# A change to a kernel

A Trainium2 kernel in Tile for eight cores. Each change is traced through the code before it is run; then its result is given, and at the end why.

## The reference

~~~python
import jax, jax.numpy as jnp
from jax import lax
import numpy as np
D_MODEL = 1024
BATCH = 1
SEQ = 1024
DEPTH = 1
CHUNK = 64
LEFT_CHUNKS = 8
BAND = (LEFT_CHUNKS + 1) * CHUNK
ATT_HEADS = 8
ATT_HEAD_DIM = 64
ATT_WIDTH = ATT_HEADS * ATT_HEAD_DIM
MAX_REL = 128
LRU_WIDTH = D_MODEL
LRU_BLOCKS = 16
LRU_BLOCK = LRU_WIDTH // LRU_BLOCKS
CONV_WIDTH = 4
LRU_C = 8.0
D_FF = 2816
N_SUB = 3
EPS = 1e-6
PROJ_SIZES = (ATT_WIDTH, ATT_WIDTH, ATT_WIDTH, LRU_WIDTH, LRU_WIDTH, D_MODEL, D_MODEL)
PROJ_WIDTH = sum(PROJ_SIZES)
kernel_name = "hybrid_chunked_attn_rglru_macaron_block"
def rmsnorm(x, g):
    xf = x.astype(jnp.float32)
    y = xf * lax.rsqrt(jnp.mean(xf * xf, axis=-1, keepdims=True) + EPS)
    return (y * g.astype(jnp.float32)).astype(x.dtype)
def modulate(h, shift, scale):
    return h * (1 + scale[:, None, :]) + shift[:, None, :]
def swiglu(h, w_gu, w_down):
    g, u = jnp.split(h @ w_gu, 2, axis=-1)
    return (jax.nn.silu(g) * u) @ w_down
def chunked_attention(q, k, v, rel_bias):
    b, s, _ = q.shape
    nc = s // CHUNK
    q = q.reshape(b, nc, CHUNK, ATT_HEADS, ATT_HEAD_DIM)
    k = k.reshape(b, nc, CHUNK, ATT_HEADS, ATT_HEAD_DIM)
    v = v.reshape(b, nc, CHUNK, ATT_HEADS, ATT_HEAD_DIM)
    pad = ((0, 0), (LEFT_CHUNKS, 0), (0, 0), (0, 0), (0, 0))
    kp, vp = jnp.pad(k, pad), jnp.pad(v, pad)
    kb = jnp.concatenate([kp[:, j:j + nc] for j in range(LEFT_CHUNKS + 1)], axis=2)
    vb = jnp.concatenate([vp[:, j:j + nc] for j in range(LEFT_CHUNKS + 1)], axis=2)
    scores = jnp.einsum('bnqhd,bnkhd->bhnqk', q, kb).astype(jnp.float32) * (ATT_HEAD_DIM ** -0.5)
    qi = jnp.arange(CHUNK)[:, None]
    kj = jnp.arange(BAND)[None, :]
    rel = jnp.clip(qi - kj + LEFT_CHUNKS * CHUNK, -MAX_REL, MAX_REL) + MAX_REL
    bias = rel_bias.astype(jnp.float32)[:, rel]
    scores = scores + bias[None, :, None, :, :]
    valid = (jnp.arange(nc)[:, None] - LEFT_CHUNKS + jnp.arange(BAND)[None, :] // CHUNK) >= 0
    scores = jnp.where(valid[None, None, :, None, :], scores, jnp.finfo(jnp.float32).min)
    p = jax.nn.softmax(scores, axis=-1).astype(v.dtype)
    out = jnp.einsum('bhnqk,bnkhd->bnqhd', p, vb)
    return out.reshape(b, s, ATT_WIDTH)
def causal_depthwise_conv(x, w, bias):
    rhs = w[:, None, :]
    y = lax.conv_general_dilated(x, rhs, window_strides=(1,), padding=[(CONV_WIDTH - 1, 0)],
                                 dimension_numbers=('NWC', 'WIO', 'NWC'),
                                 feature_group_count=x.shape[-1])
    return y + bias
def block_diag_linear(x, w, bias):
    b, s, _ = x.shape
    xb = x.reshape(b, s, LRU_BLOCKS, LRU_BLOCK)
    return jnp.einsum('bsnk,nkj->bsnj', xb, w).reshape(b, s, LRU_WIDTH) + bias
def rg_lru(x, w_a, b_a, w_x, b_x, lam):
    r = jax.nn.sigmoid(block_diag_linear(x, w_a, b_a).astype(jnp.float32))
    i = jax.nn.sigmoid(block_diag_linear(x, w_x, b_x).astype(jnp.float32))
    log_a = -LRU_C * r * jax.nn.softplus(-lam.astype(jnp.float32))
    a = jnp.exp(log_a)
    mult = jnp.sqrt(-jnp.expm1(2.0 * log_a))
    u = mult * (i * x.astype(jnp.float32))
    def combine(left, right):
        a1, b1 = left
        a2, b2 = right
        return a1 * a2, a2 * b1 + b2
    _, h = lax.associative_scan(combine, (a, u), axis=1)
    return h.astype(x.dtype)
def mixer(h, w_in, rel_bias, conv_w, conv_b, lru_wa, lru_ba, lru_wx, lru_bx, lru_lambda,
          w_att_o, w_rec_o, w_out):
    proj = h @ w_in
    idx = [int(v) for v in np.cumsum(PROJ_SIZES)[:-1]]
    q, k, v, xr, yr, g_att, g_rec = jnp.split(proj, idx, axis=-1)
    att = chunked_attention(q, k, v, rel_bias) @ w_att_o
    xr = causal_depthwise_conv(xr, conv_w, conv_b)
    rec = (rg_lru(xr, lru_wa, lru_ba, lru_wx, lru_bx, lru_lambda) * jax.nn.gelu(yr)) @ w_rec_o
    merged = jax.nn.sigmoid(g_att) * att + jax.nn.sigmoid(g_rec) * rec
    return merged @ w_out
def sandwich(x, fn, g_pre, g_post, shift, scale, gate, res_w):
    h = modulate(rmsnorm(x, g_pre), shift, scale)
    y = rmsnorm(fn(h), g_post)
    return x + res_w * gate[:, None, :] * y
def setup_float32(seed: int = 0) -> dict:
    key = jax.random.key(0)
    ks = jax.random.split(key, 24)
    L, D, F, W = DEPTH, D_MODEL, D_FF, LRU_WIDTH
    nrm = lambda k, shape, fan_in: jax.random.normal(k, shape, jnp.float32) * (fan_in ** -0.5)
    u = jax.random.uniform(ks[20], (L, W), jnp.float32, 0.9, 0.999)
    p = u ** (1.0 / LRU_C)
    lam = jnp.log(p) - jnp.log1p(-p)
    return {
        "x": jax.random.normal(ks[0], (BATCH, SEQ, D), jnp.float32),
        "c": jax.random.normal(ks[1], (BATCH, D), jnp.float32),
        "w_ada": nrm(ks[2], (L, D, N_SUB * 3 * D), D) * 0.5,
        "b_ada": 0.02 * jax.random.normal(ks[3], (L, N_SUB * 3 * D), jnp.float32),
        "norm_pre": 1.0 + 0.05 * jax.random.normal(ks[4], (L, N_SUB, D), jnp.float32),
        "norm_post": 1.0 + 0.05 * jax.random.normal(ks[5], (L, N_SUB, D), jnp.float32),
        "ffn1_w_gu": nrm(ks[6], (L, D, 2 * F), D),
        "ffn1_w_down": nrm(ks[7], (L, F, D), F),
        "w_in": nrm(ks[8], (L, D, PROJ_WIDTH), D),
        "rel_bias": 0.5 * jax.random.normal(ks[9], (L, ATT_HEADS, 2 * MAX_REL + 1), jnp.float32),
        "conv_w": nrm(ks[10], (L, CONV_WIDTH, W), CONV_WIDTH),
        "conv_b": 0.02 * jax.random.normal(ks[11], (L, W), jnp.float32),
        "lru_wa": nrm(ks[12], (L, LRU_BLOCKS, LRU_BLOCK, LRU_BLOCK), LRU_BLOCK),
        "lru_ba": 0.02 * jax.random.normal(ks[13], (L, W), jnp.float32),
        "lru_wx": nrm(ks[14], (L, LRU_BLOCKS, LRU_BLOCK, LRU_BLOCK), LRU_BLOCK),
        "lru_bx": 0.02 * jax.random.normal(ks[15], (L, W), jnp.float32),
        "lru_lambda": lam,
        "w_att_o": nrm(ks[16], (L, ATT_WIDTH, D), ATT_WIDTH),
        "w_rec_o": nrm(ks[17], (L, W, D), W),
        "w_out": nrm(ks[18], (L, D, D), D),
        "ffn2_w_gu": nrm(ks[19], (L, D, 2 * F), D),
        "ffn2_w_down": nrm(ks[21], (L, F, D), F),
    }
def reference_float32(x, c, w_ada, b_ada, norm_pre, norm_post, ffn1_w_gu, ffn1_w_down, w_in, rel_bias,
              conv_w, conv_b, lru_wa, lru_ba, lru_wx, lru_bx, lru_lambda, w_att_o, w_rec_o,
              w_out, ffn2_w_gu, ffn2_w_down):
    b = x.shape[0]
    c_act = jax.nn.silu(c)
    for l in range(DEPTH):
        mod = (c_act @ w_ada[l] + b_ada[l]).reshape(b, N_SUB, 3, D_MODEL)
        ffn1 = lambda h: swiglu(h, ffn1_w_gu[l], ffn1_w_down[l])
        mix = lambda h: mixer(h, w_in[l], rel_bias[l], conv_w[l], conv_b[l], lru_wa[l], lru_ba[l],
                              lru_wx[l], lru_bx[l], lru_lambda[l], w_att_o[l], w_rec_o[l], w_out[l])
        ffn2 = lambda h: swiglu(h, ffn2_w_gu[l], ffn2_w_down[l])
        x = sandwich(x, ffn1, norm_pre[l, 0], norm_post[l, 0], mod[:, 0, 0], mod[:, 0, 1], mod[:, 0, 2], 0.5)
        x = sandwich(x, mix, norm_pre[l, 1], norm_post[l, 1], mod[:, 1, 0], mod[:, 1, 1], mod[:, 1, 2], 1.0)
        x = sandwich(x, ffn2, norm_pre[l, 2], norm_post[l, 2], mod[:, 2, 0], mod[:, 2, 1], mod[:, 2, 2], 0.5)
    return x
_drawn_inputs = setup_float32
def setup_float32(seed=0):
    import zlib
    import numpy as np
    out = dict(_drawn_inputs(seed))
    spreads = {}
    factors = {'norm_post': 3.156, 'rel_bias': 3.193, 'conv_b': 3.043, 'lru_ba': 26.935, 'lru_bx': 8.0}
    for name, (base, spread) in spreads.items():
        noise = np.random.default_rng([zlib.crc32(name.encode()), seed]).standard_normal(out[name].shape)
        drawn = base * np.exp(spread * noise) if base else spread * noise
        out[name] = __import__('jax').numpy.asarray(drawn.astype(out[name].dtype))
    for name, factor in factors.items():
        out[name] = (out[name] * factor).astype(out[name].dtype)
    return out
def setup_inputs():
    return {k: jnp.asarray(v).astype(jnp.bfloat16) for k, v in setup_float32(0).items()}
def reference(**inputs):
    out = reference_float32(**{k: v.astype(jnp.float32) for k, v in inputs.items()})
    return jax.tree.map(lambda v: v.astype(jnp.bfloat16), out)
~~~

## The kernel

This version passes the check below.

~~~python
import concourse.bass as bass
from concourse import mybir
BF = mybir.dt.bfloat16
F32 = mybir.dt.float32
ACTF = mybir.ActivationFunctionType
ALU = mybir.AluOpType
AX = mybir.AxisListType
EIGHT = ("core_a", "core_b", "hbm")
D = 1024
DFF = 2816
FL = DFF // 8
EPS = 1e-6
NEG = -1.0e30
def input_shard_spec():
    return {
        "x": (None, EIGHT, None),
        "c": (None, EIGHT),
        "w_ada": (None, EIGHT, None),
        "rel_bias": (None, EIGHT, None),
        "conv_w": (None, None, EIGHT),
        "conv_b": (None, EIGHT),
        "lru_wa": (None, EIGHT, None, None),
        "lru_ba": (None, EIGHT),
        "lru_wx": (None, EIGHT, None, None),
        "lru_bx": (None, EIGHT),
        "lru_lambda": (None, EIGHT),
    }
def kernel(tc, ins, outs):
    nc = tc.nc
    out = outs[0]
    GROUP = [list(range(8))]
    pid = nc.sync.partition_id()
    from contextlib import ExitStack
    with ExitStack() as es:
        P = lambda name, bufs=1, **k: es.enter_context(tc.sbuf_pool(name=name, bufs=bufs, **k))
        dst = P("dst")
        cst = P("cst")
        wts = P("wts")
        reg = P("reg")
        work = P("work", 2)
        psum = es.enter_context(tc.psum_pool(name="mm", bufs=4))
        psum2 = es.enter_context(tc.psum_pool(name="mm2", bufs=2))
        es.enter_context(tc.manual_schedule(engines={mybir.EngineType.PE}))
        hta = dst.tile([128, 8, 8, 128], BF, name="hta")
        htb = dst.tile([128, 8, 8, 128], BF, name="htb")
        ract = dst.tile([128, 22, 128], BF, name="ract")
        rrec = dst.tile([128, 8, 128], BF, name="rrec")
        rg = dst.tile([128, 8, 256], BF, name="rg")
        ratt = dst.tile([128, 4, 128], BF, name="ratt")
        rmod0 = dst.tile([128, 8, 16], F32, name="rmod0")
        rmod1 = dst.tile([128, 8, 56], F32, name="rmod1")
        def after(dma, *insts):
            for i in insts:
                tc.add_manual_dep(dma.ins, i.ins.name, mybir.DependencyInfo(mybir.DependencyClass.Sync, mybir.DependencyReason.DATA),
                                  reason="load behind the exchange")
        def behind(inst, prev):
            tc.add_manual_dep(inst.ins, prev.ins.name, mybir.DependencyInfo(mybir.DependencyClass.NoSync, mybir.DependencyReason.DATA),
                              reason="issue order")
            return inst
        xb0 = cst.tile([128, 1024], BF, name="xb0")
        nc.sync.dma_start(out=xb0[:], in_=ins["x"][0])
        ccol = cst.tile([128, 1], BF, name="ccol")
        nc.scalar.dma_start(out=ccol[:], in_=ins["c"][0].rearrange("(p o) -> p o", o=1))
        rb = cst.tile([1, 257], BF, name="rb")
        rflip = cst.tile([128, 2], BF, name="rflip")
        ada = wts.tile([128, 9216], BF, name="ada", tag="A")
        nc.sync.dma_start(out=ada[:, 0:2048], in_=ins["w_ada"][0][:, 0:2048])
        vrow = cst.tile([128, 128], BF, name="vrow")
        nc.scalar.dma_start(out=vrow[0:72, :], in_=ins["b_ada"][0].rearrange("(j p) -> j p", p=128))
        nc.scalar.dma_start(out=vrow[72:96, :], in_=ins["norm_pre"][0].rearrange("s (j p) -> (s j) p", p=128))
        def load_gu(name):
            g = wts.tile([128, 8, FL], BF, name=name + "g", tag="wg")
            u = wts.tile([128, 8, FL], BF, name=name + "u", tag="wu")
            src = ins[name][0]
            d = nc.sync.dma_start(out=g[:], in_=src[:, bass.ds(pid * FL, FL)].rearrange("(k p) f -> p k f", p=128))
            second = lambda: nc.sync.dma_start(out=u[:], in_=src[:, bass.ds(pid * FL + DFF, FL)].rearrange("(k p) f -> p k f", p=128))
            return g, u, d, second
        def load_down(name, *behind):
            t = reg.tile([128, 22, 1024], BF, name=name, offset=0)
            src = ins[name][0].rearrange("(R t q) d -> t R q d", t=22, q=16)
            for a in range(22):
                after(nc.sync.dma_start(out=t[:, a, :], in_=src[a]), *behind)
            return t
        wg1, wu1, _, load_u1 = load_gu("ffn1_w_gu")
        nc.scalar.dma_start(out=vrow[96:120, :], in_=ins["norm_post"][0].rearrange("s (j p) -> (s j) p", p=128))
        vrow2 = cst.tile([8, 128], BF, name="vrow2")
        wina = wts.tile([128, 8, 384], BF, name="wina")
        winb = wts.tile([128, 8, 320], BF, name="winb")
        win = ins["w_in"][0]
        def load_win(dst_ap, base, n):
            d = nc.sync.dma_start(out=dst_ap, in_=win[:, bass.ds(pid * n + base, n)].rearrange("(k p) f -> p k f", p=128))
            after(d, lastac)
        def load_mixer():
            load_win(wina[:, :, 128:256], 1536, 128)
            load_win(wina[:, :, 0:64], 0, 64)
            load_win(wina[:, :, 64:128], 512, 64)
            load_win(wina[:, :, 256:384], 2560, 128)
            load_win(winb[:, :, 0:64], 1024, 64)
            load_win(winb[:, :, 64:192], 3584, 128)
            load_win(winb[:, :, 192:320], 4608, 128)
        ident = cst.tile([128, 128], BF, name="ident")
        anti = cst.tile([128, 128], BF, name="anti")
        halfi = cst.tile([128, 128], BF, name="halfi")
        ones = cst.tile([128, 128], BF, name="ones")
        nhalf = cst.tile([128, 1], F32, name="nhalf")
        warm = cst.tile([128, 1], F32, name="warm")
        nc.vector.memset(nhalf[:], -0.5)
        nc.scalar.activation(out=warm[:], in_=nhalf[:], func=ACTF.Silu)
        nc.vector.memset(ident[:], 0.0)
        nc.vector.memset(ones[:], 1.0)
        nc.vector.memset(anti[:], 0.0)
        nc.vector.memset(halfi[:], 0.0)
        for t, v, pat, base in ((ident, 1.0, -1, 0), (anti, 1.0, 1, -127), (halfi, 0.5, -1, 0)):
            nc.gpsimd.affine_select(out=t[:], in_=t[:], compare_op=ALU.not_equal, fill=v, base=base,
                                    pattern=[[pat, 128]], channel_multiplier=1)
        bh = cst.tile([128, 640], BF, name="bh")
        wab = cst.tile([128, 128], BF, name="wab")
        wxb = cst.tile([128, 128], BF, name="wxb")
        def load_small():
            nc.sync.dma_start(out=rflip[:], in_=ins["rel_bias"][0, 0, 0:256].rearrange("(a p) -> p a", p=128))
            nc.sync.dma_start(out=rb[:], in_=ins["rel_bias"][0])
            nc.sync.dma_start(out=vrow2[0:4, :], in_=ins["conv_w"][0])
            for i, n in enumerate(["conv_b", "lru_ba", "lru_bx", "lru_lambda"]):
                nc.sync.dma_start(out=vrow2[4 + i:5 + i, :], in_=ins[n][:, :])
            nc.gpsimd.memset(wab[:], 0.0)
            nc.gpsimd.memset(wxb[:], 0.0)
            for b in range(2):
                s = slice(64 * b, 64 * b + 64)
                nc.sync.dma_start(out=wab[s, s], in_=ins["lru_wa"][0, b])
                nc.sync.dma_start(out=wxb[s, s], in_=ins["lru_wx"][0, b])
        def position_bias():
            rrow = cst.tile([1, 768], BF, name="rrow")
            nc.vector.tensor_copy(out=rrow[:, 0:512], in_=rb[:, 256:257].to_broadcast([1, 512]))
            pfl = psum.tile([1, 256], F32, name="pfl", tag="mm")
            nc.tensor.matmul(pfl[:, 0:128], lhsT=rflip[:, 1:2], rhs=anti[:], start=True, stop=True)
            nc.tensor.matmul(pfl[:, 128:256], lhsT=rflip[:, 0:1], rhs=anti[:], start=True, stop=True)
            nc.vector.tensor_copy(out=rrow[:, 512:768], in_=pfl[:])
            rdram = nc.dram_tensor("rdram", [768], BF)
            nc.sync.dma_start(out=rdram[:].rearrange("(o n) -> o n", o=1), in_=rrow[:])
            hankel = bass.AP(tensor=rdram, offset=0, ap=[[1, 128], [1, 640]])
            nc.sync.dma_start(out=bh[:], in_=hankel)
        es.enter_context(tc.collective(
            replica_groups=GROUP,
            shared_outs=[hta[:], htb[:], ract[:], rrec[:], rg[:], ratt[:], rmod0[:], rmod1[:]],
            sems=25,
        ))
        cc = tc._current_collective
        semi = iter(cc.sems)
        def send(dst_ap, src_ap, acq, **kw):
            s = next(semi)
            inc = cc.remote_dma_broadcast_einops(dst_ap, src_ap, remote_sem=s, **kw)
            cc.wait_inc(s, inc, acquire=[acq])
        def rsqrt(ms):
            r = work.tile([128, 1], F32, name="rstd")
            nc.gpsimd.tensor_tensor(out=r[:], in0=ms, in1=nhalf[:], op=ALU.pow)
            return r
        PIECES = (0, 1, 2, 3)
        def keep_warm(n):
            pw = psum2.tile([128, 512], F32, name="pw", tag="ps")
            for i in range(n):
                nc.tensor.matmul(pw[:], lhsT=ident[:], rhs=xb0[:, 0:512], start=True, stop=True)
        def transposes(srcs, scl, shf, hsrc, ht):
            last = []
            for n, j in enumerate(PIECES):
                pt = psum.tile([128, 2, 128], F32, name="ptn", tag="mm")
                for k in range(2):
                    kk = 2 * j + k
                    for i, (xs, dg) in enumerate(srcs):
                        nc.tensor.matmul(pt[:, k, :], lhsT=xs[:, kk * 128:(kk + 1) * 128], rhs=dg[:], start=(i == 0), stop=(i == len(srcs) - 1))
                if scl is None:
                    eng = nc.scalar.copy if n % 2 else nc.vector.tensor_copy
                    last.append(eng(out=hsrc[:, 2 * j:2 * j + 2, :], in_=pt[:]))
                else:
                    for k in range(2):
                        kk = 2 * j + k
                        o = hsrc[:, kk, :]
                        sc, sf = scl[:, kk:kk + 1], shf[:, kk:kk + 1]
                        if n % 2:
                            last.append(nc.scalar.activation(out=o, in_=pt[:, k, :], func=ACTF.Identity, scale=sc, bias=sf))
                        else:
                            last.append(nc.vector.tensor_scalar(out=o, in0=pt[:, k, :], scalar1=sc, scalar2=sf, op0=ALU.mult, op1=ALU.add))
                dv = ht[:, :, 2 * j:2 * j + 2, :]
                send(dv.rearrange("p r k t -> p r (k t)"), hsrc[:, 2 * j:2 * j + 2, :].rearrange("p k t -> p (k t)"), dv,
                     repeat="R p f -> S p R f")
            return last
        cact = cst.tile([128, 1], BF, name="cact")
        nc.scalar.activation(out=cact[:], in_=ccol[:], func=ACTF.Silu)
        hs0 = work.tile([128, 8, 128], BF, name="hs", tag="hs", bufs=1)
        junk = work.tile([128, 1024], BF, name="junk", tag="junk", bufs=1)
        ss0 = cst.tile([128, 1], F32, name="ss0")
        nc.scalar.activation(out=junk[:], in_=xb0[:], func=ACTF.Square, accum_out=ss0[:])
        sxx = cst.tile([128, 1], F32, name="sxx0")
        nc.vector.tensor_scalar(out=sxx[:], in0=ss0[:], scalar1=1.0 / D, scalar2=EPS, op0=ALU.mult, op1=ALU.add)
        r0 = rsqrt(sxx[:])
        dg0 = work.tile([128, 128], BF, name="dgn")
        nc.vector.tensor_scalar_mul(out=dg0[:], in0=ident[:], scalar1=r0[:])
        def ada_piece(j0, j1, rm):
            n = j1 - j0
            pm = psum.tile([128, n], F32, name="pm", tag="mm")
            for j in range(n):
                nc.tensor.matmul(pm[:, j:j + 1], lhsT=ada[:, (j0 + j) * 128:(j0 + j + 1) * 128], rhs=cact[:], start=True, stop=True)
            sm = cst.tile([128, n], F32, name=f"sm{j0}")
            cp = nc.vector.tensor_copy(out=sm[:], in_=pm[:])
            send(rm[:], sm[:], rm[:], repeat="R p f -> S p R f")
            return cp
        smc = ada_piece(0, 16, rmod0)
        last0 = transposes([(xb0, dg0)], None, None, hs0, hta)
        after(load_u1(), *last0)
        mod = cst.tile([128, 72], F32, name="mod")
        scl0 = cst.tile([128, 8], F32, name="scl0")
        arrived = []
        def bulk1():
            d = nc.sync.dma_start(out=ada[:, 2048:9216], in_=ins["w_ada"][0][:, 2048:9216])
            after(d, *arrived)
            load_small()
            return load_down("ffn1_w_down", *arrived)
        wreco = wts.tile([128, 8, 1024], BF, name="wreco")
        watto = wts.tile([128, 4, 1024], BF, name="watto")
        pvec = psum.tile([128, 128], F32, name="pvec", tag="mm")
        nc.tensor.matmul(pvec[:, 0:120], lhsT=vrow[0:120, :], rhs=ident[0:120, 0:120], start=True, stop=True)
        vec = cst.tile([128, 128], F32, name="vec")
        nc.vector.tensor_copy(out=vec[:, 0:120], in_=pvec[:, 0:120])
        def mod_finish(j0, j1, rm):
            nc.vector.tensor_reduce(out=mod[:, j0:j1], in_=rm[:].rearrange("p r j -> p j r"), axis=AX.X, op=ALU.add)
            nc.vector.tensor_add(out=mod[:, j0:j1], in0=mod[:, j0:j1], in1=vec[:, j0:j1])
        scl = [scl0] + [cst.tile([128, 8], F32, name=f"scl{s}") for s in (1, 2)]
        gcol = [cst.tile([128, 8], F32, name=f"gcol{s}") for s in range(3)]
        grow = [cst.tile([128, 1024], BF, name=f"grow{s}") for s in range(3)]
        shf = [mod[:, 24 * s:24 * s + 8] for s in range(3)]
        def mk_scl(s):
            nc.vector.scalar_tensor_tensor(out=scl[s][:], in0=mod[:, 24 * s + 8:24 * s + 16], scalar=1.0,
                                           in1=vec[:, 72 + 8 * s:80 + 8 * s], op0=ALU.add, op1=ALU.mult)
        def mk_gate(s):
            nc.vector.scalar_tensor_tensor(out=gcol[s][:], in0=mod[:, 24 * s + 16:24 * s + 24], scalar=(0.5, 1.0, 0.5)[s],
                                           in1=vec[:, 96 + 8 * s:104 + 8 * s], op0=ALU.mult, op1=ALU.mult)
            dgg = work.tile([128, 8, 128], BF, name="dgg", tag="junk", bufs=1)
            nc.vector.tensor_tensor(out=dgg[:], in0=ident[:].unsqueeze(1).to_broadcast([128, 8, 128]),
                                    in1=gcol[s][:].unsqueeze(2).to_broadcast([128, 8, 128]), op=ALU.mult)
            pb = psum2.tile([128, 1024], F32, name="pb", tag="ps")
            for h in range(2):
                nc.tensor.matmul(pb[:, h * 512:(h + 1) * 512], lhsT=ones[:], rhs=dgg[:, 4 * h:4 * h + 4, :], start=True, stop=True)
            nc.scalar.copy(out=grow[s][:], in_=pb[:])
        mod_finish(0, 16, rmod0)
        mk_scl(0)
        for k in range(8):
                v = hta[:, :, k, :]
                i = nc.vector.tensor_scalar(out=v, in0=v, scalar1=scl[0][:, k:k + 1], scalar2=shf[0][:, k:k + 1], op0=ALU.mult, op1=ALU.add)
                if k == 0:
                    arrived.append(i)
        wd1 = bulk1()
        dcw = cst.tile([128, 4, 128], BF, name="dcw")
        hba = cst.tile([128, 2], F32, name="hba")
        sp = cst.tile([128, 1], F32, name="sp")
        ch = cst.tile([128, 1], F32, name="ch")
        nch = cst.tile([128, 1], F32, name="nch")
        def lru_vectors():
            pvec = psum.tile([128, 128], F32, name="pvec", tag="mm")
            nc.tensor.matmul(pvec[:, 0:8], lhsT=vrow2[:], rhs=ident[0:8, 0:8], start=True, stop=True)
            nc.vector.tensor_copy(out=vec[:, 120:128], in_=pvec[:, 0:8])
            for j in range(4):
                nc.vector.tensor_scalar_mul(out=dcw[:, j, :], in0=ident[:], scalar1=vec[:, 120 + j:121 + j])
            nc.vector.tensor_scalar_mul(out=hba[:], in0=vec[:, 125:127], scalar1=0.5)
            nc.scalar.activation(out=sp[:], in_=vec[:, 127:128], func=ACTF.Softplus, scale=-1.0)
            nc.vector.tensor_scalar_mul(out=ch[:], in0=sp[:], scalar1=-4.0)
            nc.vector.tensor_scalar_mul(out=nch[:], in0=sp[:], scalar1=2.0)
        TS = ((0, 8), (8, 16), (16, 22))
        def ffn_up(ht, wg, wu, hook=None, g_first=False):
            for i, (t0, t1) in enumerate(TS):
                if i == 2 and hook is not None:
                    hook()
                m = (t1 - t0) * 16
                cs = slice(t0 * 16, t1 * 16)
                pg = [psum.tile([128, 512], F32, name="pg", tag="mm") for _ in range(2)]
                pu = psum2.tile([128, 2, 512], F32, name="pu", tag="ps")
                gm = lambda k: [nc.tensor.matmul(pg[h][0:m, :], lhsT=wg[:, k, cs], rhs=ht[:, 4 * h:4 * h + 4, k, :], start=(k == 0), stop=(k == 7)) for h in range(2)]
                um = lambda k: [nc.tensor.matmul(pu[0:m, h, :], lhsT=wu[:, k, cs], rhs=ht[:, 4 * h:4 * h + 4, k, :], start=(k == 0), stop=(k == 7)) for h in range(2)]
                if i == 0 and g_first:
                    for f in (gm, um):
                        for k in range(8):
                            f(k)
                else:
                    for k in range(8):
                        gm(k)
                        um(k)
                ac = work.tile([128, 1024], BF, name="ac")
                for h in range(2):
                    sg = work.tile([128, 512], BF, name="sg")
                    nc.scalar.activation(out=sg[0:m, :], in_=pg[h][0:m, :], func=ACTF.Silu)
                    la = nc.vector.tensor_tensor(out=ac[0:m, h * 512:(h + 1) * 512], in0=pu[0:m, h, :], in1=sg[0:m, :], op=ALU.mult)
                dv = ract[:, t0:t1, :]
                send(dv, ac[0:m].rearrange("p (s f) -> p s f", s=8), dv, rearrange="R (t q) S f -> S (R q) t f", sizes=dict(q=16))
            return la
        def ffn_down(wd, hook=None):
            py = [psum.tile([128, 512], F32, name="py", tag="mm") for _ in range(2)]
            for i, (t0, t1, h) in enumerate(((0, 8, 0), (8, 16, 0), (0, 16, 1), (16, 22, 0), (16, 22, 1))):
                for t in range(t0, t1):
                    nc.tensor.matmul(py[h][:], lhsT=ract[:, t, :], rhs=wd[:, t, h * 512:(h + 1) * 512], start=(t == 0), stop=(t == 21))
                if hook is not None:
                    hook(i)
            return py
        def norm_chain(py, s, x_f, x_b, sxx, xname, final=False):
            ssy = work.tile([128, 2], F32, name="ssy", bufs=1)
            syy = work.tile([128, 2], F32, name="syy", bufs=1)
            sxy = work.tile([128, 2], F32, name="sxy", bufs=1)
            yg = work.tile([128, 1024], BF, name="yg", bufs=1)
            sy0 = work.tile([128, 1], F32, name="sy0", bufs=1)
            hcs = [slice(h * 512, (h + 1) * 512) for h in range(2)]
            def sq_y(h):
                junk = work.tile([128, 512], BF, name="junka", tag="junka")
                nc.scalar.activation(out=junk[:], in_=py[h][:], func=ACTF.Square, accum_out=ssy[:, h:h + 1])
            def gated(h):
                return nc.vector.tensor_tensor(out=yg[:, hcs[h]], in0=py[h][:], in1=grow[s][:, hcs[h]], op=ALU.mult)
            def cross(h):
                junk = work.tile([128, 512], BF, name="junkv", tag="junkv")
                nc.vector.scalar_tensor_tensor(out=junk[:], in0=yg[:, hcs[h]], scalar=2.0 / D, in1=x_b[:, hcs[h]],
                                               op0=ALU.mult, op1=ALU.mult, accum_out=sxy[:, h:h + 1])
            def sq_yg(h):
                junk = work.tile([128, 512], BF, name="junka", tag="junka")
                nc.scalar.activation(out=junk[:], in_=yg[:, hcs[h]], func=ACTF.Square, accum_out=syy[:, h:h + 1])
            sq_y(0)
            gated(0)
            nc.vector.tensor_scalar_add(out=sy0[:], in0=ssy[:, 0:1], scalar1=D * EPS)
            sq_y(1)
            gated(1)
            if not final:
                for h in range(2):
                    cross(h)
                    sq_yg(h)
            ms = work.tile([128, 1], F32, name="ms")
            nc.vector.tensor_scalar(out=ms[:], in0=ssy[:, 1:2], scalar1=sy0[:], scalar2=1.0 / D, op0=ALU.add, op1=ALU.mult)
            r = rsqrt(ms[:])
            if final:
                x3 = work.tile([128, 1024], BF, name=xname, tag="junk", bufs=1)
                for h in range(2):
                    hc = slice(h * 512, (h + 1) * 512)
                    nc.vector.scalar_tensor_tensor(out=x3[:, hc], in0=yg[:, hc], scalar=r[:], in1=x_f[:, hc], op0=ALU.mult, op1=ALU.add)
                return x3
            s2 = work.tile([128, 2], F32, name="s2", bufs=1)
            nc.vector.tensor_scalar(out=s2[:, 0:1], in0=syy[:, 0:1], scalar1=syy[:, 1:2], scalar2=1.0 / D, op0=ALU.add, op1=ALU.mult)
            nc.vector.tensor_add(out=s2[:, 1:2], in0=sxy[:, 0:1], in1=sxy[:, 1:2])
            t1 = work.tile([128, 1], F32, name="t1", bufs=1)
            nc.vector.tensor_scalar(out=t1[:], in0=s2[:, 0:1], scalar1=r[:], scalar2=s2[:, 1:2], op0=ALU.mult, op1=ALU.add)
            sxn = cst.tile([128, 1], F32, name="sx" + xname)
            nc.vector.tensor_scalar(out=sxn[:], in0=t1[:], scalar1=r[:], scalar2=sxx[:], op0=ALU.mult, op1=ALU.add)
            r2 = rsqrt(sxn[:])
            dga = work.tile([128, 128], BF, name="dgna")
            dgb = work.tile([128, 128], BF, name="dgnb")
            nc.vector.tensor_scalar(out=dga[:], in0=ident[:], scalar1=r[:], scalar2=r2[:], op0=ALU.mult, op1=ALU.mult)
            nc.vector.tensor_scalar_mul(out=dgb[:], in0=ident[:], scalar1=r2[:])
            return yg, r, [(yg, dga), (x_b, dgb)], sxn
        def mod_rest():
            ada_piece(16, 72, rmod1)
            lru_vectors()
            position_bias()
        def gates(i):
            if i in (1, 2):
                mk_gate(i - 1)
        lastac = ffn_up(hta, wg1, wu1, mod_rest, g_first=True)
        load_mixer()
        after(nc.sync.dma_start(out=watto[:], in_=ins["w_att_o"][0].rearrange("(p t) d -> p t d", t=4)), lastac)
        mod_finish(16, 72, rmod1)
        mk_scl(1)
        mk_scl(2)
        py1 = ffn_down(wd1, gates)
        wout = wts.tile([128, 8, 1024], BF, name="wout", tag="A")
        yg1, rr1, srcs, sxx1 = norm_chain(py1, 0, xb0, xb0, sxx, "x1")
        keep_warm(14)
        hs1 = work.tile([128, 8, 128], BF, name="hs", tag="hs", bufs=1)
        last1 = transposes(srcs, scl[1], shf[1], hs1, htb)
        x1 = cst.tile([128, 1024], F32, name="x1")
        after(nc.scalar.activation(out=warm[:], in_=nhalf[:], func=ACTF.Gelu_apprx_tanh), *last1)
        i = nc.vector.scalar_tensor_tensor(out=x1[:], in0=yg1[:], scalar=rr1[:], in1=xb0[:], op0=ALU.mult, op1=ALU.add)
        after(i, *last1)
        x1b = work.tile([128, 1024], BF, name="xbf", bufs=1)
        nc.vector.tensor_copy(out=x1b[:], in_=x1[:])
        wg2, wu2, d, load_u2 = load_gu("ffn2_w_gu")
        d = (d, load_u2())
        d = (nc.sync.dma_start(out=wreco[:], in_=ins["w_rec_o"][0].rearrange("(k p) d -> p k d", p=128)),) + d + (
            nc.sync.dma_start(out=wout[:], in_=ins["w_out"][0].rearrange("(k p) d -> p k d", p=128)),)
        for i in d:
            after(i, *last1)
        for r, c in ((slice(64, 128), slice(576, 640)), (slice(0, 64), slice(0, 64))):
            after(nc.vector.memset(bh[r, c], NEG), *last1)
        off = [0]
        def rt(shape, dt, name, nbuf=1):
            sz = 1
            for v in shape[1:]:
                sz *= v
            sz *= 4 if dt == F32 else 2
            sz = -(-sz // 32) * 32
            t = [reg.tile(shape, dt, name=f"{name}{i}", offset=off[0] + i * sz) for i in range(nbuf)]
            off[0] += sz * nbuf
            assert off[0] <= 22 * 2048, off[0]
            return t[0] if nbuf == 1 else t
        xrp = rt([128, 1028], BF, "xrp")
        xc = rt([128, 1024], BF, "xc")
        tr = rt([128, 1024], F32, "tr")
        aa = rt([128, 1024], F32, "aa")
        ti = rt([128, 1024], BF, "ti")
        sq = rt([128, 1024], BF, "sq")
        bb = rt([128, 1024], BF, "bb")
        gy = rt([128, 1024], BF, "gy")
        rec = rt([128, 1024], BF, "rec")
        qk = rt([128, 1024], BF, "qk")
        kp = rt([128, 1024], BF, "kp")
        vv = rt([128, 8, 128], BF, "vv")
        gs = rt([128, 8, 256], BF, "gs")
        ats = rt([64, 8, 128], BF, "ats")
        pe = rt([128, 640], BF, "pe", 2)
        pT = rt([128, 5, 128], BF, "pT", 2)
        after(nc.vector.memset(xrp[:, 0:4], 0.0), *last1)
        after(nc.vector.memset(kp[64:128, :], 0.0), *last1)
        after(nc.vector.memset(vv[:, :, 64:128], 0.0), *last1)
        keep_warm(8)
        pxr = [psum.tile([128, 512], F32, name="pxr", tag="mm") for _ in range(2)]
        pqk = [psum.tile([128, 512], F32, name="pqk", tag="mm") for _ in range(2)]
        pyr = psum2.tile([128, 2, 512], F32, name="pyr", tag="ps")
        for k in range(8):
            for lo, pp in ((128, (pxr[0][:], pxr[1][:])), (0, (pqk[0][:], pqk[1][:])), (256, (pyr[:, 0, :], pyr[:, 1, :]))):
                for h in range(2):
                    nc.tensor.matmul(pp[h], lhsT=wina[:, k, lo:lo + 128], rhs=htb[:, 4 * h:4 * h + 4, k, :], start=(k == 0), stop=(k == 7))
        nc.vector.tensor_copy(out=xrp[:, 4:516], in_=pxr[0][:])
        nc.scalar.copy(out=xrp[:, 516:1028], in_=pxr[1][:])
        for h in range(2):
            hs = slice(h * 512, (h + 1) * 512)
            nc.scalar.activation(out=qk[:, hs], in_=pqk[h][:], func=ACTF.Copy, scale=0.125)
            nc.vector.tensor_copy(out=kp[0:64, hs], in_=pqk[h][64:128, :])
        nc.scalar.activation(out=gy[:], in_=pyr[:].rearrange("p h f -> p (h f)"), func=ACTF.Gelu_apprx_tanh)
        def vproj(R):
            pv = psum.tile([128, 320], F32, name="pv", tag="mm")
            for k in range(8):
                nc.tensor.matmul(pv[:], lhsT=htb[:, R, k, :], rhs=winb[:, k, :], start=(k == 0), stop=(k == 7))
            nc.vector.tensor_copy(out=vv[:, R, 0:64], in_=pv[:, 0:64].rearrange("p (q t) -> p t q", t=4))
            return nc.scalar.activation(out=gs[:, R, :], in_=pv[:, 64:320], func=ACTF.Tanh, scale=0.5)
        span = lambda R: (max(0, R - 4), R + 1 - max(0, R - 4))
        def scores(R):
            b0, nb = span(R)
            nk = nb * 128
            j0 = (b0 - (R - 4)) * 128
            ps = psum2.tile([128, 640], F32, name="ps", tag="ps")
            for a, b in ((0, min(nk, 512)), (512, nk)):
                if b <= a:
                    continue
                nc.tensor.matmul(ps[:, a:b], lhsT=qk[:, R * 128:(R + 1) * 128], rhs=kp[:, b0 * 128 + a:b0 * 128 + b], start=True, stop=False)
                nc.tensor.matmul(ps[:, a:b], lhsT=anti[:], rhs=bh[:, j0 + a:j0 + b], start=False, stop=True)
            nm = work.tile([128, 1], F32, name="nm")
            nc.vector.reduce_max(out=nm[:], in_=ps[:, 0:nk], axis=AX.X, negate=True)
            su = work.tile([128, 1], F32, name="su")
            ex = nc.scalar.activation(out=pe[R % 2][:, 0:nk], in_=ps[:, 0:nk], func=ACTF.Exp, bias=nm[:], accum_out=su[:])
            ri = work.tile([128, 1], F32, name="ri")
            nc.vector.reciprocal(out=ri[:], in_=su[:])
            dg = work.tile([128, 128], BF, name="dga")
            nc.vector.tensor_scalar_mul(out=dg[:], in0=ident[:], scalar1=ri[:])
            return dg, su, ex
        def ptrans(R, dg):
            b0, nb = span(R)
            for a, b in ((0, min(nb, 4)), (4, nb)):
                if b <= a:
                    continue
                ptp = psum.tile([128, 4, 128], F32, name="ptp", tag="mm")
                for kb in range(a, b):
                    nc.tensor.matmul(ptp[:, kb - a, :], lhsT=pe[R % 2][:, kb * 128:(kb + 1) * 128], rhs=dg[:], start=True, stop=True)
                if a == 0:
                    nc.scalar.copy(out=pT[R % 2][:, a:b, :], in_=ptp[:, 0:b - a, :])
                else:
                    nc.vector.tensor_copy(out=pT[R % 2][:, a:b, :], in_=ptp[:, 0:b - a, :])
        def pvmul(R):
            b0, nb = span(R)
            po = psum.tile([128, 128], F32, name="po", tag="mm")
            for kb in range(nb):
                nc.tensor.matmul(po[:], lhsT=vv[:, b0 + kb, :], rhs=pT[R % 2][:, kb, :], start=(kb == 0), stop=(kb == nb - 1))
            nc.vector.tensor_copy(out=ats[:, R, :], in_=po[0:64, :])
        vproj(0)
        for h in range(2):
            pc = psum.tile([128, 512], F32, name="pc", tag="mm")
            for j in range(4):
                nc.tensor.matmul(pc[:], lhsT=dcw[:, j, :], rhs=xrp[:, h * 512 + 1 + j:h * 512 + 513 + j], start=(j == 0), stop=(j == 3))
            nc.vector.tensor_scalar_add(out=xc[:, h * 512:(h + 1) * 512], in0=pc[:], scalar1=vec[:, 124:125])
        dgs = {}
        dgs[0], _, ex0 = scores(0)
        t1 = vproj(1)
        last = []
        for h in range(2):
            hs = slice(h * 512, (h + 1) * 512)
            for w, o, b in ((wab, tr, 0), (wxb, ti, 1)):
                pr = psum.tile([128, 512], F32, name="pr", tag="mm")
                nc.tensor.matmul(pr[:], lhsT=w[:], rhs=xc[:, hs], start=True, stop=True)
                behind(nc.scalar.activation(out=o[:, hs], in_=pr[:], func=ACTF.Tanh, scale=0.5, bias=hba[:, b:b + 1]), t1)
        dgs[1], _, ex1 = scores(1)
        for h in range(2):
            hs = slice(h * 512, (h + 1) * 512)
            nc.scalar.activation(out=aa[:, hs], in_=tr[:, hs], func=ACTF.Tanh, scale=nch[:], bias=nch[:])
        root = nc.scalar.activation(out=sq[:], in_=aa[:], func=ACTF.Sqrt)
        pre = nc.scalar.activation(out=warm[:], in_=nhalf[:], func=ACTF.Exp)
        for i in (pre, ex0, ex1):
            behind(i, root)
        for R in (2, 3, 4):
            behind(vproj(R), pre)
        for h in range(2):
            hs = slice(h * 512, (h + 1) * 512)
            nc.vector.scalar_tensor_tensor(out=xc[:, hs], in0=ti[:, hs], scalar=1.0, in1=xc[:, hs], op0=ALU.add, op1=ALU.mult)
            nc.vector.tensor_scalar_add(out=tr[:, hs], in0=aa[:, hs], scalar1=1.0)
            nc.vector.reciprocal(out=tr[:, hs], in_=tr[:, hs])
            nc.vector.tensor_scalar(out=aa[:, hs], in0=tr[:, hs], scalar1=2.0, scalar2=-1.0, op0=ALU.mult, op1=ALU.add)
            nc.gpsimd.tensor_tensor(out=xc[:, hs], in0=xc[:, hs], in1=sq[:, hs], op=ALU.mult)
            nc.gpsimd.tensor_tensor(out=bb[:, hs], in0=tr[:, hs], in1=xc[:, hs], op=ALU.mult)
        for R in range(8):
            ptrans(R, dgs[R])
            if R + 2 < 8:
                dgs[R + 2], su7, _ = scores(R + 2)
            if R < 2:
                hs = slice(R * 512, (R + 1) * 512)
                nc.vector.tensor_tensor_scan(out=tr[:, hs], data0=aa[:, hs], data1=bb[:, hs], initial=tr[:, 511:512] if R else 0.0, op0=ALU.mult, op1=ALU.add)
                nc.gpsimd.tensor_tensor(out=rec[:, hs], in0=tr[:, hs], in1=gy[:, hs], op=ALU.mult)
            if R == 2:
                send(rrec[:], rec[:].rearrange("p (s f) -> p s f", s=8), rrec[:], rearrange="R p S f -> S p R f")
            if R + 5 < 8:
                vproj(R + 5)
            if R == 3:
                send(rg[:], gs[:], rg[:], rearrange="R p S f -> S p R f")
            if R >= 1:
                pvmul(R - 1)
        pvmul(7)
        send(ratt[:], ats[:], ratt[:], rearrange="R (t q) S f -> S (R q) t f", sizes=dict(q=16))
        nc.scalar.activation(out=warm[:], in_=su7[:], func=ACTF.Silu)
        prec = psum2.tile([128, 2, 512], F32, name="prec", tag="ps")
        m12 = [work.tile([128, 1024], BF, name=f"m{i}", bufs=1) for i in range(2)]
        for h in range(2):
            for k in range(8):
                nc.tensor.matmul(prec[:, h, :], lhsT=rrec[:, k, :], rhs=wreco[:, k, h * 512:(h + 1) * 512], start=(k == 0), stop=(k == 7))
        g4 = lambda ap: ap.rearrange("p (r f) -> p r f", r=4)
        for h in range(2):
            nc.vector.scalar_tensor_tensor(out=g4(m12[0][:, h * 512:(h + 1) * 512]), in0=rg[:, 4 * h:4 * h + 4, 128:256], scalar=1.0,
                                           in1=g4(prec[:, h, :]), op0=ALU.add, op1=ALU.mult)
        mgT = work.tile([128, 8, 128], BF, name="mgT", bufs=1)
        for h in range(2):
            pa = psum.tile([128, 512], F32, name="pa", tag="mm")
            for t in range(4):
                nc.tensor.matmul(pa[:], lhsT=ratt[:, t, :], rhs=watto[:, t, h * 512:(h + 1) * 512], start=(t == 0), stop=(t == 3))
            nc.vector.scalar_tensor_tensor(out=g4(m12[1][:, h * 512:(h + 1) * 512]), in0=rg[:, 4 * h:4 * h + 4, 0:128], scalar=1.0,
                                           in1=g4(pa[:]), op0=ALU.add, op1=ALU.mult)
        for h in range(2):
            pt = psum.tile([128, 4, 128], F32, name="ptm", tag="mm")
            for k in range(4):
                kk = 4 * h + k
                for i in range(2):
                    nc.tensor.matmul(pt[:, k, :], lhsT=m12[i][:, kk * 128:(kk + 1) * 128], rhs=halfi[:], start=(i == 0), stop=(i == 1))
            nc.vector.tensor_copy(out=mgT[:, 4 * h:4 * h + 2, :], in_=pt[:, 0:2, :])
            nc.scalar.copy(out=mgT[:, 4 * h + 2:4 * h + 4, :], in_=pt[:, 2:4, :])
        py2 = [psum.tile([128, 512], F32, name="py2", tag="mm") for _ in range(2)]
        for k0, h in ((0, 0), (0, 1), (4, 0), (4, 1)):
            for k in range(k0, k0 + 4):
                nc.tensor.matmul(py2[h][:], lhsT=mgT[:, k, :], rhs=wout[:, k, h * 512:(h + 1) * 512], start=(k == 0), stop=(k == 7))
        yg2, rr2, srcs, sxx2 = norm_chain(py2, 1, x1, x1b, sxx1, "x2")
        keep_warm(14)
        hs2 = work.tile([128, 8, 128], BF, name="hs", tag="hs", bufs=1)
        last2 = transposes(srcs, scl[2], shf[2], hs2, hta)
        x2 = cst.tile([128, 1024], F32, name="x2")
        after(nc.vector.scalar_tensor_tensor(out=x2[:], in0=yg2[:], scalar=rr2[:], in1=x1[:], op0=ALU.mult, op1=ALU.add), *last2)
        wd2 = load_down("ffn2_w_down", *last2)
        keep_warm(7)
        ffn_up(hta, wg2, wu2, lambda: mk_gate(2))
        py3 = ffn_down(wd2)
        x3 = norm_chain(py3, 2, x2, None, None, "x3", final=True)
        ov = out[0].rearrange("(r p) d -> p r d", p=128)
        for h in range(2):
            o3 = htb[:, 4 * h:4 * h + 4].rearrange("p r k t -> p (r k t)").rearrange("p (r f) -> p r f", r=8)
            send(o3, x3[:, h * 512:(h + 1) * 512], o3, repeat="R p f -> S p R f")
            nc.sync.dma_start(out=ov[:, :, h * 512:(h + 1) * 512], in_=o3)
~~~

## The check

Each version is built for the chip and then run in the instruction-level simulator with its race detector on. The run must end, and the outputs must be finite and agree with the reference within bounds. A version can fail by a data race, a semaphore race, a deadlock, NaN or inf, wrong values, a read of memory that it has not written, or a refusal by the build. The simulator fills memory that was never written with NaN and refuses most reads of bytes that still belong to an earlier tile. Tile gives a tile its slot at its first write; tiles of one tag take their slots in the order in which the code first writes them, while other ready work may be reordered; a deadlock over slots is found when the kernel is built. The race detector takes semaphore waits and drains, with what follows from them, as order. Queue order serves between TensorE's matmuls and transposes, except in the row-tile case below; on another engine it does not order a compute instruction's write after an earlier compute instruction's read, whatever the distance. It also counts as data races, when nothing orders them, two engines on one PSUM bank and 32-partition quadrant, reads included; two matmuls from different row tiles of one tiling mode into one bank and quadrant; and two Pool instructions in which different Q7 cores both read or both write the same 16 partitions, the cores being counted from each operand's start partition. A wait on an engine's compute instruction covers its earlier compute instructions. Most reads of SBUF or PSUM bytes last written under another tensor's name are refused, padding included.

## Change 1, to the kernel above

~~~diff
--- before.py
+++ after.py
@@ -130,7 +130,8 @@
                 nc.sync.dma_start(out=wxb[s, s], in_=ins["lru_wx"][0, b])
         def position_bias():
             rrow = cst.tile([1, 768], BF, name="rrow")
-            nc.vector.tensor_copy(out=rrow[:, 0:512], in_=rb[:, 256:257].to_broadcast([1, 512]))
+            rr = nc.vector.tensor_copy(out=rrow[:, 0:512], in_=rb[:, 256:257].to_broadcast([1, 512]))
+            behind(rr, last0[2])
             pfl = psum.tile([1, 256], F32, name="pfl", tag="mm")
             nc.tensor.matmul(pfl[:, 0:128], lhsT=rflip[:, 1:2], rhs=anti[:], start=True, stop=True)
             nc.tensor.matmul(pfl[:, 128:256], lhsT=rflip[:, 0:1], rhs=anti[:], start=True, stop=True)
@@ -406,7 +407,7 @@
         vv = rt([128, 8, 128], BF, "vv")
         gs = rt([128, 8, 256], BF, "gs")
         ats = rt([64, 8, 128], BF, "ats")
-        pe = rt([128, 640], BF, "pe", 2)
+        pe = rt([128, 640], BF, "pe", 3)
         pT = rt([128, 5, 128], BF, "pT", 2)
         after(nc.vector.memset(xrp[:, 0:4], 0.0), *last1)
         after(nc.vector.memset(kp[64:128, :], 0.0), *last1)
@@ -446,10 +447,10 @@
             nm = work.tile([128, 1], F32, name="nm")
             nc.vector.reduce_max(out=nm[:], in_=ps[:, 0:nk], axis=AX.X, negate=True)
             su = work.tile([128, 1], F32, name="su")
-            ex = nc.scalar.activation(out=pe[R % 2][:, 0:nk], in_=ps[:, 0:nk], func=ACTF.Exp, bias=nm[:], accum_out=su[:])
+            ex = nc.scalar.activation(out=pe[R % 3][:, 0:nk], in_=ps[:, 0:nk], func=ACTF.Exp, bias=nm[:], accum_out=su[:])
             ri = work.tile([128, 1], F32, name="ri")
             nc.vector.reciprocal(out=ri[:], in_=su[:])
-            dg = work.tile([128, 128], BF, name="dga")
+            dg = work.tile([128, 128], BF, name="dga", bufs=3)
             nc.vector.tensor_scalar_mul(out=dg[:], in0=ident[:], scalar1=ri[:])
             return dg, su, ex
         def ptrans(R, dg):
@@ -459,11 +460,12 @@
                     continue
                 ptp = psum.tile([128, 4, 128], F32, name="ptp", tag="mm")
                 for kb in range(a, b):
-                    nc.tensor.matmul(ptp[:, kb - a, :], lhsT=pe[R % 2][:, kb * 128:(kb + 1) * 128], rhs=dg[:], start=True, stop=True)
+                    nc.tensor.matmul(ptp[:, kb - a, :], lhsT=pe[R % 3][:, kb * 128:(kb + 1) * 128], rhs=dg[:], start=True, stop=True)
                 if a == 0:
-                    nc.scalar.copy(out=pT[R % 2][:, a:b, :], in_=ptp[:, 0:b - a, :])
+                    tail = nc.scalar.copy(out=pT[R % 2][:, a:b, :], in_=ptp[:, 0:b - a, :])
                 else:
                     nc.vector.tensor_copy(out=pT[R % 2][:, a:b, :], in_=ptp[:, 0:b - a, :])
+            return tail
         def pvmul(R):
             b0, nb = span(R)
             po = psum.tile([128, 128], F32, name="po", tag="mm")
@@ -477,52 +479,51 @@
                 nc.tensor.matmul(pc[:], lhsT=dcw[:, j, :], rhs=xrp[:, h * 512 + 1 + j:h * 512 + 513 + j], start=(j == 0), stop=(j == 3))
             nc.vector.tensor_scalar_add(out=xc[:, h * 512:(h + 1) * 512], in0=pc[:], scalar1=vec[:, 124:125])
         dgs = {}
-        dgs[0], _, ex0 = scores(0)
-        t1 = vproj(1)
-        last = []
-        for h in range(2):
+        def gate_mm(h):
             hs = slice(h * 512, (h + 1) * 512)
             for w, o, b in ((wab, tr, 0), (wxb, ti, 1)):
                 pr = psum.tile([128, 512], F32, name="pr", tag="mm")
                 nc.tensor.matmul(pr[:], lhsT=w[:], rhs=xc[:, hs], start=True, stop=True)
-                behind(nc.scalar.activation(out=o[:, hs], in_=pr[:], func=ACTF.Tanh, scale=0.5, bias=hba[:, b:b + 1]), t1)
+                nc.scalar.activation(out=o[:, hs], in_=pr[:], func=ACTF.Tanh, scale=0.5, bias=hba[:, b:b + 1])
+        dgs[0], _, ex0 = scores(0)
+        gate_mm(0)
+        t1 = vproj(1)
+        gate_mm(1)
         dgs[1], _, ex1 = scores(1)
         for h in range(2):
             hs = slice(h * 512, (h + 1) * 512)
-            nc.scalar.activation(out=aa[:, hs], in_=tr[:, hs], func=ACTF.Tanh, scale=nch[:], bias=nch[:])
-        root = nc.scalar.activation(out=sq[:], in_=aa[:], func=ACTF.Sqrt)
-        pre = nc.scalar.activation(out=warm[:], in_=nhalf[:], func=ACTF.Exp)
-        for i in (pre, ex0, ex1):
-            behind(i, root)
-        for R in (2, 3, 4):
-            behind(vproj(R), pre)
+            nc.scalar.activation(out=bb[:, hs], in_=tr[:, hs], func=ACTF.Tanh, scale=nch[:], bias=nch[:])
+        root = behind(nc.scalar.activation(out=sq[:], in_=bb[:], func=ACTF.Sqrt, scale=0.25), t1)
+        pre = behind(nc.scalar.activation(out=warm[:], in_=nhalf[:], func=ACTF.Exp), root)
+        behind(ex0, pre)
+        behind(ex1, pre)
+        for R in (2, 3, 4, 5):
+            behind(vproj(R), ex1)
         for h in range(2):
             hs = slice(h * 512, (h + 1) * 512)
+            behind(nc.scalar.activation(out=aa[:, hs], in_=tr[:, hs], func=ACTF.Exp, scale=ch[:], bias=ch[:]), ex1)
             nc.vector.scalar_tensor_tensor(out=xc[:, hs], in0=ti[:, hs], scalar=1.0, in1=xc[:, hs], op0=ALU.add, op1=ALU.mult)
-            nc.vector.tensor_scalar_add(out=tr[:, hs], in0=aa[:, hs], scalar1=1.0)
-            nc.vector.reciprocal(out=tr[:, hs], in_=tr[:, hs])
-            nc.vector.tensor_scalar(out=aa[:, hs], in0=tr[:, hs], scalar1=2.0, scalar2=-1.0, op0=ALU.mult, op1=ALU.add)
             nc.gpsimd.tensor_tensor(out=xc[:, hs], in0=xc[:, hs], in1=sq[:, hs], op=ALU.mult)
-            nc.gpsimd.tensor_tensor(out=bb[:, hs], in0=tr[:, hs], in1=xc[:, hs], op=ALU.mult)
         for R in range(8):
-            ptrans(R, dgs[R])
             if R + 2 < 8:
                 dgs[R + 2], su7, _ = scores(R + 2)
+            tail = ptrans(R, dgs[R])
             if R < 2:
                 hs = slice(R * 512, (R + 1) * 512)
+                nc.vector.scalar_tensor_tensor(out=bb[:, hs], in0=aa[:, hs], scalar=1.0, in1=xc[:, hs], op0=ALU.add, op1=ALU.mult)
                 nc.vector.tensor_tensor_scan(out=tr[:, hs], data0=aa[:, hs], data1=bb[:, hs], initial=tr[:, 511:512] if R else 0.0, op0=ALU.mult, op1=ALU.add)
                 nc.gpsimd.tensor_tensor(out=rec[:, hs], in0=tr[:, hs], in1=gy[:, hs], op=ALU.mult)
             if R == 2:
                 send(rrec[:], rec[:].rearrange("p (s f) -> p s f", s=8), rrec[:], rearrange="R p S f -> S p R f")
-            if R + 5 < 8:
-                vproj(R + 5)
+            if R + 6 < 8:
+                vproj(R + 6)
             if R == 3:
                 send(rg[:], gs[:], rg[:], rearrange="R p S f -> S p R f")
             if R >= 1:
                 pvmul(R - 1)
         pvmul(7)
         send(ratt[:], ats[:], ratt[:], rearrange="R (t q) S f -> S (R q) t f", sizes=dict(q=16))
-        nc.scalar.activation(out=warm[:], in_=su7[:], func=ACTF.Silu)
+        behind(nc.scalar.activation(out=warm[:], in_=nhalf[:], func=ACTF.Silu), tail)
         prec = psum2.tile([128, 2, 512], F32, name="prec", tag="ps")
         m12 = [work.tile([128, 1024], BF, name=f"m{i}", bufs=1) for i in range(2)]
         for h in range(2):
~~~

### Trace

1. Hunks in order.
 - `position_bias`: the copy into `rrow[:, 0:512]` gets `behind(rr, last0[2])`.
 - `pe` goes from 2 to 3 buffers at fixed offsets in `reg`, which shifts `pT`.
 - `scores`: `pe[R % 3]`, and `dga` with `bufs=3`.
 - `ptrans`: reads `pe[R % 3]` and returns `tail`.
 - Gate matmuls: moved into `gate_mm(h)` and split around `vproj(1)`; their edges to `t1` are gone.
 - Recurrence: `bb` holds the tanh, `sq` is a Sqrt with scale 0.25, `aa` is Exp with `ch`, and the reciprocal chain and the Pool product into `bb` are gone. `vproj(2..5)` are issued behind `ex1`.
 - Main loop: `scores(R+2)` before `ptrans(R)`, a new DVE `scalar_tensor_tensor` into `bb`, `vproj(R+6)`, and the Silu warm reads `nhalf` behind `tail`.

2. `last0` has four entries. With `scl is None`, n=2 selects `nc.vector.tensor_copy`, so `last0[2]` is a DVE instruction like `rr`. The NoSync edge stays on one engine, and no data dependence between the two is replaced by it. `transposes` for `hta` is traced before `mod_rest`, and no work of it needs `rrow`. No cycle forms.

3. Space in `reg`, in bytes: xrp 2080, xc 2048 (4128), tr 4096 (8224), aa 4096 (12320), ti 14368, sq 16416, bb 18464, gy 20512, rec 22560, qk 24608, kp 26656, vv 28704, gs 4096 (32800), ats 34848, pe 3×1280 (38688), pT 2×1280 (41248). The assert's limit is 45056, so it holds.

4. Whole SBUF, since `dga` adds 256 bytes. dst 47872; cst about 24512; wts 18432+5632+5632+6144+5120+16384+8192 = 65536; reg 45056; work about 27392 with `dga` at 768. The sum is about 210368, against about 208 KiB. About 2.5 KB remains, so it fits.

5. Are `pe` indices consistent? R=0 writes `pe[0]`, R=1 `pe[1]`, R=2 `pe[2]`, R=3 `pe[0]`, R=7 `pe[1]`. `ptrans(R)` uses the same modulus, and reads nb·128 = nk columns, exactly those Exp wrote (R=2: 384; R=5: 640). `ex3` overwrites `pe[0]` after `ptrans(0)`, which precedes `scores(3)` on PE. Tile sees that reader and puts in the wait. `pT[R % 2]` at R=2 needs `pvmul(0)`, issued in trip 1, so it is free in time.

6. `dga` slots: before `ptrans(0)`, dg0, dg1 and dg2 are live, which are three. dg3 is written in trip 1 and needs dg0's release by `ptrans(0)` in trip 0. With two slots dg2 would have waited for `ptrans(0)`, which follows `scores(2)`; three removes that squeeze. `nm`, `su` and `ri` keep two: nm2 needs `ex0`, su2 needs ri0, ri2 needs dg0's computation. None waits for `ptrans`.

7. Does the forced PE order hang over PSUM? Tag `ps`: pyr, ps0, ps1, ps2, and so on, two slots. ps1 needs `gy`'s read of `pyr`; ps2 needs `ex0`; ps3 needs `ex1`. Tag `mm`: pv0, pc, pc, pr, pr, pv1, pr, pr, pv2, pv3, pv4, pv5. The gate reads and `t1` release their tiles without any edge to Exp. pv2 to pv5 can fill all four slots, and their `gs` reads are behind `ex1`. What does `ex1` need? `scores(1)`, which PE issued before pv2, its max on DVE, and `pre`. `pre` needs `root`, `root` needs `t1` and the two `bb` tanhs, and those need `tr` from both `gate_mm` calls, all before pv2. Nothing goes back to a later PE instruction. After pv5, `scores(2)` needs only `ex0`, behind `pre`. ptp0 then takes pv2's slot once its DVE copy and `gs` read are done. The chain ends.

8. Later trips: trip 1 issues scores(3), ptp1, pv7, po0; trip 4 scores(6), two ptp, po3; trip 7 two ptp, po6, then po7. Each slot's readers depend only on earlier PE work. `vproj` covers 0, 1, 2..5, then 6 and 7 in trips 0 and 1; `send(rg...)` at R=3 comes after the last write of `gs`. `vv[:, 5]` is ready long before `pvmul(5)`. The sends and their semaphores keep their number and order.

9. Algebra. Let s = sp, r=(1+tr)/2, y = 2s(1+tr), t = tanh y. Then a = exp(-4s(1+tr)), which is Exp with `scale=ch[:], bias=ch[:]`, as `ch` is -4·sp. The wanted multiplier sqrt(1-a²) equals 2·sqrt(t)/(1+t), and 1/(1+t) = (1+a)/2, so it is sqrt(t)·(1+a). The code has sq = sqrt(t/4) = sqrt(t)/2, xc = (ti+1)·xc = 2·i·x, product i·x·sqrt(t), and then `(aa + 1) * xc`. It matches. The lost factor 2 is taken by scale 0.25. t is now bf16: relative rounding about 2^-9, halved by the root, comparable with roundings `xc` already has. 1+tr is not negative beyond what the earlier Sqrt already met, and bf16 rounding keeps sign, so no new NaN source.

10. Hazards on `bb`, `tr`, `aa`, `xc`. ACT writes `bb` by halves, `root` reads all of it, and DVE overwrites bb[0:512] in trip 0. Tile records that cross-engine write after read; besides, `xc` there depends on `sq` through Pool. `scan` overwrites `tr[:, hs]` after both the bb-tanh and the `aa` Exp read it; the scan reads `aa`, so the Exp has ended. `ch` is written in `lru_vectors`, traced earlier. In trip 1 `initial=tr[:, 511:512]` is the output of trip 0's scan, tracked by Tile. Pool's `xc` product starts at partition 0 on all operands, so each Q7 core keeps its 16 partitions, as the Trainium skill's GPSIMD page describes.

11. Operands of the new DVE instruction: `aa` fp32 and `xc` bf16, both SBUF from partition 0, output SBUF. The VectorE page's hang needs two SBUF inputs in different quadrants; these share one. The operands of the `bb` tanhs and the `aa` Exps are SBUF with [128,1] scale and bias.

12. Are the other NoSync edges all on one engine? root/t1, pre/root, ex0/pre, ex1/pre, gs Tanh/ex1 (`vproj` returns the ACT instruction), aa Exp/ex1, and Silu/`tail`, where `tail` is always the a=0 `nc.scalar.copy`: all ACT. No pair shares bytes, so no needed wait is weakened. `warm` is only written after earlier writes and never consumed; `nhalf` is constant.

13. Bank sharing: `pv` is read by DVE and ACT, and `ps` by both, each in one tile, which Tile serializes by bank. The a=0 and a=4 ptp tiles are different banks.

14. Weighing: space, slots, algebra and ordering close. The riskiest access is the reuse of `bb` for the tanh, then overwritten in the loop; it closes on `xc` depending on `sq=Sqrt(bb)`. The second is pv2..pv5 filling all `mm` slots behind `ex1`, closed by `scores(1)` standing before them on PE. The forecast is a pass.

Verdict before the run: it passes the check (chance of passing: 90 in 100).

### Result

The version passed the check.

## Why change 1 passed

A near version gave wrong values:

~~~text
AssertionError: relative error 2.464450e-01 > 2e-2
assert 0.24644501493611895 < 0.02
~~~

From that version to this one:

~~~diff
--- before.py
+++ after.py
@@ -408,5 +408,5 @@
         gs = rt([128, 8, 256], BF, "gs")
         ats = rt([64, 8, 128], BF, "ats")
-        pe = rt([128, 640], BF, "pe", 2)
+        pe = rt([128, 640], BF, "pe", 3)
         pT = rt([128, 5, 128], BF, "pT", 2)
         after(nc.vector.memset(xrp[:, 0:4], 0.0), *last1)
@@ -448,8 +448,8 @@
             nc.vector.reduce_max(out=nm[:], in_=ps[:, 0:nk], axis=AX.X, negate=True)
             su = work.tile([128, 1], F32, name="su")
-            ex = nc.scalar.activation(out=pe[R % 2][:, 0:nk], in_=ps[:, 0:nk], func=ACTF.Exp, bias=nm[:], accum_out=su[:])
+            ex = nc.scalar.activation(out=pe[R % 3][:, 0:nk], in_=ps[:, 0:nk], func=ACTF.Exp, bias=nm[:], accum_out=su[:])
             ri = work.tile([128, 1], F32, name="ri")
             nc.vector.reciprocal(out=ri[:], in_=su[:])
-            dg = work.tile([128, 128], BF, name="dga")
+            dg = work.tile([128, 128], BF, name="dga", bufs=3)
             nc.vector.tensor_scalar_mul(out=dg[:], in0=ident[:], scalar1=ri[:])
             return dg, su, ex
@@ -461,5 +461,5 @@
                 ptp = psum.tile([128, 4, 128], F32, name="ptp", tag="mm")
                 for kb in range(a, b):
-                    nc.tensor.matmul(ptp[:, kb - a, :], lhsT=pe[R % 2][:, kb * 128:(kb + 1) * 128], rhs=dg[:], start=True, stop=True)
+                    nc.tensor.matmul(ptp[:, kb - a, :], lhsT=pe[R % 3][:, kb * 128:(kb + 1) * 128], rhs=dg[:], start=True, stop=True)
                 if a == 0:
                     tail = nc.scalar.copy(out=pT[R % 2][:, a:b, :], in_=ptp[:, 0:b - a, :])
~~~

The risky move is issue order: trip R now traces `scores(R + 2)` before `ptrans(R, dgs[R])`. `pe` consists of tiles made once by `rt`, so Tile keeps reads and writes of them in traced order and cannot tell one trip's data from another's. What keeps them apart is `pe[R % 3]`, in `ex` and in the `ptrans` matmul alike. Three score blocks are live when `scores(2)` has run, in `pe[0]`, `pe[1]` and `pe[2]`. The next write to `pe[0]`, from `scores(3)`, comes after `ptrans(0)`.

With `pe[R % 2]` in the near version, `scores(2)` rewrites `pe[0]` before `ptrans(0)` is traced. So trips 0 to 5 transpose the exponentials of chunk pair R + 2 scaled by the reciprocal sum in `dgs[R]`; only trips 6 and 7 are right. Every access is ordered and the bytes are written under their own name, so the message is only `relative error 2.464450e-01 > 2e-2`.

`dga` is different: each call takes a pool tile, so with two slots the third write would wait for `ptrans(0)` instead of replacing live data. Its `bufs=3` looks like a matter of waiting, not values (not run alone). The rule comes from the code and from Tile's tracking in traced order. The original kernel was safe with two because `ptrans(R, dgs[R])` stood first.

On a chip. No chip run of this version is shown, and a pass in the simulator leaves that open.

The trace in hindsight. The forecast was right. Step 5 decided it: it followed `pe[0]`, `pe[1]`, `pe[2]` and found `scores(3)` behind `ptrans(0)`. Step 6 rightly treated `dga` as a wait. Step 14 ranked the reuse of `bb` as riskiest, although the `pe` rotation is what the near version shows breaking. The recounts agree: 41248 of 45056 bytes in `reg`, 210368 of about 208 KiB in all. The pass settles the `mm` and `ps` slot chain of step 7 and, within the check's bound, the bf16 tanh of step 9.

To carry over. When a change moves a producer ahead of an older consumer over tiles made once and indexed by a modulus, count the blocks live at the new point: too small a modulus gives ordered but wrong data, with no race to report.
